# A change to a kernel

A Trainium2 kernel in Tile. Each change is traced through the code before it is run; then its result is given, and at the end why.

## The inputs

From the reference program:

~~~python
D_MODEL = 1024
BATCH = 1
SEQ = 2048
DEPTH = 1
DEC_BATCH = 8
DEC_SEQ = 1
PAST_LEN = 8192
PAGE_SIZE = 128
HEAD_DIM = 64
ATT_HEADS = 8
KV_HEADS = 4
GROUP = ATT_HEADS // KV_HEADS
ATT_WIDTH = ATT_HEADS * HEAD_DIM
KV_WIDTH = KV_HEADS * HEAD_DIM
IDX_HEADS = 8
IDX_DIM = 32
TOPK = 256
POOL_WINDOWS = (2, 4, 8, 16)
N_POOL_GROUPS = 4
POOL_GROUP_DIM = 64
POOL_WIDTH = N_POOL_GROUPS * POOL_GROUP_DIM
POOL_STATE = 15
MEM_HEADS = 4
MEM_WIDTH = MEM_HEADS * HEAD_DIM
N_MEM = 256
MIX_WIDTH = ATT_WIDTH + POOL_WIDTH + MEM_WIDTH
D_FF = 2816
CONV_WIDTH = 3
NUM_BUCKETS = 32
MAX_DISTANCE = 2048
QB = 128
EPS = 1e-6
IN_SIZES = (ATT_WIDTH, KV_WIDTH, KV_WIDTH, IDX_HEADS * IDX_DIM, IDX_DIM, IDX_HEADS, POOL_WIDTH, MEM_WIDTH)
N_IN = sum(IN_SIZES)
kernel_name = 'hymba_dsa_pool_memory_decoder_step'
~~~

The reference program's inputs, by name, type and shape:

~~~text
x_prompt: float32 [1, 2048, 1024]
x_sample: float32 [8, 1, 1024]
mem_prompt: float32 [1, 256, 1024]
cache_k: float32 [1, 640, 128, 4, 64]
cache_v: float32 [1, 640, 128, 4, 64]
cache_idx_k: float32 [1, 640, 128, 32]
cache_mem_k: float32 [1, 8, 256, 4, 64]
cache_mem_v: float32 [1, 8, 256, 4, 64]
state_pool: float32 [1, 8, 15, 256]
state_conv: float32 [1, 8, 2, 5632]
page_table: int32 [8, 64]
rel_bias: float32 [32, 8]
norm1_g: float32 [1, 1024]
w_in: float32 [1, 1024, 1832]
q_norm_g: float32 [1, 64]
k_norm_g: float32 [1, 64]
mem_norm_g: float32 [1, 1024]
w_mem_kv: float32 [1, 1024, 512]
mq_norm_g: float32 [1, 64]
mk_norm_g: float32 [1, 64]
w_pool: float32 [1, 4, 64, 64]
pool_scale: float32 [1, 256]
w_out: float32 [1, 1024, 1024]
norm2_g: float32 [1, 1024]
w_up: float32 [1, 1024, 5632]
conv_w: float32 [1, 3, 5632]
conv_b: float32 [1, 5632]
w_down: float32 [1, 2816, 1024]
~~~

## The kernel

This version passes the check below. Parts that the changes do not touch are left out, as marked.

~~~python
import math
from contextlib import ExitStack
import numpy as np
import concourse.bass as bass
import concourse.tile as tile
from concourse import mybir
from concourse._compat import with_exitstack
F32 = mybir.dt.float32
F32R = mybir.dt.float32r
BF = mybir.dt.bfloat16
I32 = mybir.dt.int32
U32 = mybir.dt.uint32
AF = mybir.ActivationFunctionType
OP = mybir.AluOpType
AX = mybir.AxisListType
PSUM = bass.MemoryType.PSUM
DRAM = bass.MemoryType.DRAM
EPS = 1e-6
BIG = 2.0 ** 100
FMAX = float(np.finfo(np.float32).max)
TQ = 128
S = 2048
NB = S // TQ
D = 1024
KC = D // 128
NS = 8
HD = 64
FF = 2816
NF = FF // 128
TABW = 2176
MAGIC = float(0x5F3759DF)
TGT = 252.5
ITERS = 9
GROUPS = (((2, 3, 4, 5), (9, 8, 7, 6)), ((10, 11, 12), (15, 14, 13)))
COLS = [b for g in GROUPS for half in g for b in half]
def search_consts():
    from statistics import NormalDist
    nd = NormalDist()
    o = np.zeros((128, 5, len(COLS)), np.float32)
    for j, b in enumerate(COLS):
        for p in range(128):
            n = b * TQ + p + 1
            z = nd.inv_cdf(1.0 - TGT / n)
            lo, hi = z - 0.8, z + 0.8
            o[p, :, j] = z, lo, hi, n * (1.0 - nd.cdf(lo)) - TGT, n * (1.0 - nd.cdf(hi)) - TGT
    return o
def consts():
    return {"onehot": bias_onehot(), "search": search_consts()}
def bias_onehot():
    d = np.arange(2048)
    large = 16 + np.floor(np.log(np.maximum(d, 1) / 16.0) / math.log(128.0) * 16.0 + 1e-9).astype(np.int64)
    b = np.where(d < 16, d, np.minimum(large, 31))
    o = np.zeros((32, TABW), np.float32)
    o[b, 2047 - d] = 1.0
    return o
@with_exitstack
def tile_decoder(ctx, tc, I, O, C, dbg=None, upto=99):
# ... lines 58 to 61 left out
    def pool(name, bufs=1, side="left", stack=ctx, **kw):
        if "space" not in kw:
            kw["reuse_waits"] = "tile"
        return stack.enter_context(tc.tile_pool(name=name, bufs=bufs, side=side, **kw))
# ... lines 66 to 68 left out
    ident = cst.tile([128, 128], F32, name="ident")
# ... lines 70 to 72 left out
    flip = cst.tile([128, 128], F32, name="flip")
# ... lines 74 to 76 left out
    negJ = cst.tile([128, 128], BF, name="negJ")
    nc.vector.tensor_scalar(negJ, flip, -BIG, None, op0=OP.mult)
    comb = cst.tile([128, 2, 128], F32, name="comb")
# ... lines 80 to 84 left out
    lom = cst.tile([128, 1], F32, name="lom")
    his = cst.tile([128, 1], F32, name="his")
# ... lines 87 to 89 left out
    vcol = cst.tile([128, 32], F32, name="vcol")
    convc = cst.tile([128, 4, NF * 2], F32, name="convc")
    with tc.tile_pool(name="vps", bufs=1, space=PSUM) as vps, tc.tile_pool(name="vsb", bufs=1) as vsb:
        vrow = vsb.tile([128, 128], F32, name="vrow")
# ... lines 94 to 99 left out
        for nm in ("q_norm_g", "mq_norm_g"):
# ... lines 101 to 103 left out
        pv = vps.tile([128, 128], F32, name="pv")
        nc.tensor.transpose(pv, vrow, ident)
        nc.vector.tensor_copy(vcol, pv[:, 0:32])
        crow = vsb.tile([NF * 2, 4, 128], F32, name="crow")
# ... lines 108 to 110 left out
        pc = vps.tile([128, 4, NF * 2], F32, name="pc")
# ... lines 112 to 118 left out
    qg8 = cst.tile([128, 2], F32, name="qg8")
    nc.vector.tensor_scalar(qg8, vcol[:, 26:28], HD ** -0.5, None, op0=OP.mult)
    def bcast_rows(dst, src, n, p=128):
        dma(dst, bass.AP(tensor=src.tensor, offset=src.offset, ap=[[0, p], [1, n]]))
    kgb = cst.tile([128, 64], F32, name="kgb")
    bcast_rows(kgb, I["k_norm_g"], 64)
    mkgb = cst.tile([128, 64], F32, name="mkgb")
    bcast_rows(mkgb, I["mk_norm_g"], 64)
    tab_d = dram.tile([8, TABW], F32, name="tab_d")
    btab_d = dram.tile([2048, 8], F32, name="btab_d")
    qh_d = dram.tile([4, 128, S], F32, name="qh_d")
    ql_d = dram.tile([4, 128, S], F32, name="ql_d")
    mqh_d = dram.tile([2, 128, S], F32, name="mqh_d")
    mql_d = dram.tile([2, 128, S], F32, name="mql_d")
    mix_d = dram.tile([8, 128, S], F32, name="mix_d")
    x1_d = dram.tile([S + NS, D], F32, name="x1_d")
    hh_d = dram.tile([KC, 128, S + NS], F32, name="hh_d")
    hl_d = dram.tile([KC, 128, S + NS], F32, name="hl_d")
    snew_d = dram.tile([NS, 1], F32, name="snew_d")
    nflag_d = dram.tile([NS, 1], F32, name="nflag_d")
    crow_d = dram.tile([512, 132], F32, name="crow_d")
    s_iq_d = dram.tile([NS, 256], F32, name="s_iq_d")
    s_B_d = dram.tile([NS, 296], F32, name="s_B_d")
    s_mq_d = dram.tile([NS, 256], F32, name="s_mq_d")
    s_q_d = dram.tile([NS, 512], F32, name="s_q_d")
    with tc.tile_pool(name="bps", bufs=2, space=PSUM) as bps, tc.tile_pool(name="bsb", bufs=1) as bsb:
        oh = bsb.tile([32, TABW], F32, name="oh")
        dma(oh, C["onehot"])
        rb = bsb.tile([32, 8], F32, name="rb")
        dma(rb, I["rel_bias"])
        tsb = bsb.tile([8, TABW], F32, name="tsb")
        for c0 in range(0, TABW, 512):
            n = min(512, TABW - c0)
            p = bps.tile([8, 512], F32, name="ptab")
# ... lines 153 to 155 left out
        p = bps.tile([128, 16, 8], F32, name="pbt")
        for c in range(16):
            nc.tensor.matmul(p[:, c, :], oh[:, 128 * c:128 * c + 128], rb, start=True, stop=True)
        bsbt = bsb.tile([128, 16, 8], F32, name="bsbt")
        nc.vector.tensor_copy(bsbt, p)
        dma(btab_d.rearrange("(c p) h -> p c h", p=128), bsbt)
    def rsqrt(ss, p, n, scale, eng=None):
        v = eng or nc.vector
        x = small.tile([128, n], F32, name=f"rsx{n}", bufs=2)
        y = small.tile([128, n], F32, name=f"rsy{n}", bufs=2)
        a = small.tile([128, n], F32, name=f"rsa{n}", bufs=2)
# ... lines 167 to 173 left out
        return y
    def split_psum(ps, hi, lo):
        nc.scalar.activation(hi, ps, AF.Copy)
        nc.vector.tensor_tensor(lo, ps, hi.bitcast(F32), op=OP.subtract)
    def split_w(pool_, raw, hi, lo, g):
        nc.scalar.activation(hi, raw, AF.Copy, scale=g)
        nc.vector.scalar_tensor_tensor(lo, raw, g, hi.bitcast(F32), op0=OP.mult, op1=OP.subtract)
# ... lines 181 to 183 left out
    def load_x_T(b, xpool, xps, sq=None):
        p = TQ if b < NB else NS
        xt = xpool.tile([128, D], F32, name="xt")
        dma(xt[:p], xp[b * TQ:b * TQ + TQ] if b < NB else xs)
        if sq is not None:
            junk = xpool.tile([128, D], mybir.dt.uint8, name="xjunk", bufs=1)
            nc.scalar.activation(junk[:p], xt[:p], AF.Square, accum_out=sq[:p])
        xh, xl = [], []
        for half in range(2):
            xh.append(xpool.tile([128, 4, 128], F32R, name="xh", bufs=3))
            xl.append(xpool.tile([128, 4, 128], F32R, name="xl", bufs=2))
            px = xps.tile([128, 4, 128], F32, name="tp")
# ... lines 196 to 199 left out
        return p, lambda k: xh[k // 4][:, k % 4, :p], lambda k: xl[k // 4][:, k % 4, :p]
    def project(p, xh, xl, outs):
        for k in range(KC):
            for ps, wh, wl in outs:
                nc.tensor.matmul(ps, xh(k), wh(k), start=(k == 0), stop=False)
                nc.tensor.matmul(ps, xh(k), wl(k), start=False, stop=False)
            for ps, wh, wl in outs:
                nc.tensor.matmul(ps, xl(k), wh(k), start=False, stop=(k == KC - 1))
    def head_rms(ps, p, nh, rst, wp, tag):
        sq = wp.tile([128, 8 if tag in "qk" else nh, HD], F32, name="hsq", bufs=1)[:, :nh]
        nc.scalar.activation(sq[:p], ps, AF.Square, scale=rst)
        ss = small.tile([128, nh], F32, name=f"{tag}ss")
        nc.vector.tensor_reduce(ss[:p], sq[:p], axis=AX.X, op=OP.add)
        y = rsqrt(ss[:p], p, nh, 1.0 / HD)
        nc.vector.tensor_scalar(y, y, rst, None, op0=OP.mult)
        o = wp.tile([128, nh, HD], F32, name=f"{tag}n", bufs=1 if nh > 4 else 2)
        nc.vector.tensor_tensor(o[:p], ps, y[:, :, None].to_broadcast([p, nh, HD]), op=OP.mult)
        return o
    rst = cst.tile([128, NB + 1], F32, name="rst")
    keep = pool("keep")
    s_mix = keep.tile([128, 8, NS], F32, name="s_mix")
    wpool = keep.tile([128, 2, 128], F32, name="wpool")
# ... lines 222 to 225 left out
    sgain = keep.tile([NS, 2, HD], F32, name="sgain")
# ... lines 227 to 232 left out
    sc = {b: scp.tile([128, (b + 1) * TQ], F32, name=f"sc{b}") for b in COLS}
    tp_ = pool("tp_", side="right", stack=scst)
    srch = tp_.tile([128, 5, nb], F32, name="srch")
    dma(srch, C["search"])
    ssum = tp_.tile([128, 2, nb], F32, name="ssum")
    nc.vector.memset(ssum, 0.0)
    ssq = tp_.tile([128, nb], F32, name="ssq")
    junkA = tp_.tile([128, S], mybir.dt.uint8, name="junkA")
    junkD = tp_.tile([128, S], mybir.dt.uint8, name="junkD")
    with ExitStack() as st:
# ... lines 243 to 245 left out
        NA = 552
        HA = NA // 2
        wAh = ap_.tile([128, KC, NA], F32R, name="wAh")
        wAl = ap_.tile([128, KC, NA], F32R, name="wAl")
        for k in range(KC):
            for c in range(0, NA, HA):
                raw = ap2.tile([128, HA], F32, name="wraw")
                dma(raw, w_in[k * 128:k * 128 + 128, 1024 + c:1024 + c + HA])
                split_w(ap2, raw, wAh[:, k, c:c + HA], wAl[:, k, c:c + HA], g1(k))
        wrec = ap_.tile([128, 2, 16], F32, name="wrec")
        nc.gpsimd.iota(wrec, pattern=[[0, 2], [1, 16]], base=1, channel_multiplier=0,
                       allow_small_or_imprecise_dtypes=True)
        wlast = ap_.tile([128, 2, 1], F32, name="wlast")
# ... lines 259 to 263 left out
        ikst = ap_.tile([128, S], F32R, name="ikst")
        uT = None
        def windows(u, n, name):
            w = 15 + n
            a = ap_.tile([128, 2, w], F32, name=name + "a")
            c = ap_.tile([128, 2, w], F32, name=name + "b")
            G = nc.gpsimd.tensor_tensor
            G(a[:, :, 1:w], u[:, :, 1:w], u[:, :, 0:w - 1], op=OP.add)
            G(c[:, :, 3:w], a[:, :, 3:w], a[:, :, 1:w - 2], op=OP.add)
            nc.gpsimd.tensor_copy(a[64:128, 0, 15:w], c[64:128, 0, 15:w])
            G(a[:, 1, 7:w], c[:, 1, 7:w], c[:, 1, 3:w - 4], op=OP.add)
            G(c[:, 1, 15:w], a[:, 1, 15:w], a[:, 1, 7:w - 8], op=OP.add)
            nc.gpsimd.tensor_copy(a[64:128, 1, 15:w], c[64:128, 1, 15:w])
            return a[:, :, 15:w]
        def pool_map(u, n, first, name, put):
            s = windows(u, n, name)
            z = ap_.tile([128, 2, n], F32, name=name + "z")
# ... lines 281 to 286 left out
            for c in range(2):
                pp = aps.tile([128, 512], F32, name="pj")
                nc.tensor.matmul(pp[:, :n], wpool[:, c, :], z[:, c, :], start=True, stop=True)
                put(c, pp[:, :n])
        for b in range(NB + 1):
            sq = small.tile([128, 1], F32, name="xsq")
# ... lines 293 to 296 left out
            pA = aps.tile([128, HA], F32, name="pj")
            pB = aps.tile([128, HA], F32, name="pj")
            project(p, xh, xl, [(pA[:p], lambda k: wAh[:, k, 0:HA], lambda k: wAl[:, k, 0:HA]),
                                (pB[:p], lambda k: wAh[:, k, HA:], lambda k: wAl[:, k, HA:])])
            z = ap2.tile([128, NA], F32, name="zA")
# ... lines 302 to 312 left out
            pt = aps.tile([128, 2, 128], F32, name="tp")
            for j in range(2):
                nc.tensor.transpose(pt[:, j, :], z[:, 296 + 128 * j:424 + 128 * j], ident)
            if b % 2 == 0:
                old, uT = uT, ap2.tile([128, 2, 15 + 256], F32, name="uT")
# ... lines 318 to 323 left out
            if b % 2 == 1:
                t0 = q0 - 128
                def put(c, ps):
                    o = ap2.tile([128, 256], F32, name="po")
                    nc.scalar.activation(o, ps, AF.Copy, scale=psc(c))
                    dma(mix_d[4 + c, :, t0:t0 + 256], o)
                pool_map(uT, 256, b == 1, "pw", put)
            ikd = ap2.tile([128, 4, 32], F32, name="ikd")
            nc.gpsimd.tensor_copy(ikd, z[:, None, 256:288].to_broadcast([128, 4, 32]))
            pt = aps.tile([128, 2, 128], F32, name="tp")
# ... lines 334 to 339 left out
            iws = small.tile([128, 8], F32, name="iws")
            nc.vector.tensor_scalar(iws, z[:, 288:296], 8 ** -0.5, None, op0=OP.mult)
            iqst = []
            for half in range(2):
                iqd = ap2.tile([128, 4, 4, 32], F32, name="iqd")
                src = z[:, 128 * half:128 * half + 128].rearrange("p (h o d) -> p h o d", o=1, d=32)
                nc.gpsimd.tensor_copy(iqd, src.to_broadcast([128, 4, 4, 32]))
                pt = aps.tile([128, 4, 128], F32, name="tp")
                for j in range(4):
                    nc.tensor.transpose(pt[:, j, :], iqd[:, j], ident)
                dst = ap2.tile([128, 4, 128], F32R, name="iqst", bufs=3)
# ... lines 351 to 353 left out
            N = (b + 1) * TQ
            ng = (N + 1023) // 1024
            G = N // ng
# ... lines 357 to 359 left out
            for h in range(8):
                for g in range(ng):
                    ps = aps.tile([128, 1024], F32, name="isc")
# ... lines 363 to 366 left out
                    rl = ap2.tile([128, 1024], F32, name="rl", bufs=3)
# ... lines 368 to 386 left out
    with ExitStack() as st:
# ... lines 388 to 390 left out
        wBh = bp.tile([128, KC, 1280], F32R, name="wBh")
        wBl = bp.tile([128, KC, 1280], F32R, name="wBl")
        for k in range(KC):
            for c in range(0, 1280, 256):
                raw = bp2.tile([128, 256], F32, name="wraw")
# ... lines 396 to 398 left out
        for b in range(NB + 1):
            p, xh, xl = load_x_T(b, bp2, bps)
            rs = rst[:p, b:b + 1]
            z = bp2.tile([128, 20, HD], F32, name="zB")
            zf = z.rearrange("p h d -> p (h d)")
            pq = [bps.tile([128, 512], F32, name="pj", bufs=3) for _ in range(3)]
# ... lines 405 to 410 left out
            ss = small.tile([128, 16], F32, name="hss")
            for i in range(2):
                sq = bp2.tile([128, 8, HD], F32, name="hsq", bufs=1)
# ... lines 414 to 430 left out
            pt = bps.tile([128, 4, 128], F32, name="tp")
            for j in range(4):
                nc.tensor.matmul(pt[:, j, :], zf[:, 128 * j:128 * j + 128], flip, start=True, stop=True)
            qh = bp2.tile([128, 4, 128], F32R, name="qh", bufs=1)
            ql = bp2.tile([128, 4, 128], F32R, name="ql", bufs=1)
# ... lines 436 to 439 left out
            pt = bps.tile([128, 2, 128], F32, name="tp")
            for j in range(2):
                nc.tensor.transpose(pt[:, j, :], zf[:, 768 + 128 * j:896 + 128 * j], ident)
            mqh = bp2.tile([128, 2, 128], F32R, name="mqh", bufs=1)
            mql = bp2.tile([128, 2, 128], F32R, name="mql", bufs=1)
# ... lines 445 to 452 left out
    kst = kvp.tile([128, 4, S], F32R, name="kst")
    nsel = [kvp.tile([128, (b + 1) * TQ], BF, name=f"nsel{b}") for b in range(NB)]
    tps = pool("tps", side="right", stack=scst, space=PSUM)
    tq = pool("tq", bufs=2, side="right", stack=scst)
    V = nc.vector
# ... lines 458 to 461 left out
    ones = tp_.tile([128, 1], F32, name="ones")
    V.memset(ones, 1.0)
    i8 = tp_.tile([128, 8], F32, name="i8")
    nc.gpsimd.iota(i8, pattern=[[1, 8]], base=1, channel_multiplier=0, allow_small_or_imprecise_dtypes=True)
    def choose(gi):
        cd, ca = GROUPS[gi]
        blocks = list(cd) + list(ca)
        n, nd = len(blocks), len(cd)
        j0 = COLS.index(blocks[0])
        sl = slice(j0, j0 + n)
        T = lambda nm, dt=F32, k=None: tp_.tile([128, n] if k is None else [128, k, n], dt, name=f"{nm}{gi}")
        rn, hn = T("rn"), T("hn")
        for i, b in enumerate(blocks):
            V.memset(rn[:, i:i + 1], 1.0 / ((b + 1) * TQ))
            V.memset(hn[:, i:i + 1], (b + 1) * TQ / 2.0 - TGT)
        mean, var, sd, a = T("mean"), T("var"), T("sd"), T("a")
        V.tensor_tensor(mean, ssum[:, 0, sl], ssum[:, 1, sl], op=OP.add)
        V.tensor_tensor(mean, mean, rn, op=OP.mult)
        V.tensor_tensor(var, ssq[:, sl], rn, op=OP.mult)
        V.tensor_tensor(a, mean, mean, op=OP.mult)
        V.tensor_tensor(var, var, a, op=OP.subtract)
        V.tensor_scalar(var, var, 1e-20, None, op0=OP.max)
        V.tensor_scalar(sd.bitcast(I32), var.bitcast(I32), -0.5, MAGIC, op0=OP.mult, op1=OP.add)
        for _ in range(2):
            V.tensor_tensor(a, var, sd, op=OP.mult)
            V.scalar_tensor_tensor(a, a, -0.5, sd, op0=OP.mult, op1=OP.mult)
            V.scalar_tensor_tensor(sd, a, 1.5, sd, op0=OP.add, op1=OP.mult)
        V.tensor_tensor(sd, sd, var, op=OP.mult)
        cur, lo, hi, df = T("cur", k=2), T("lo", k=2), T("hi", k=2), T("df", k=2)
        for t, z in ((cur, 0), (lo, 1), (hi, 2)):
            V.tensor_tensor(t[:, 0], srch[:, z, sl], sd, op=OP.mult)
            V.tensor_tensor(t[:, 0], t[:, 0], mean, op=OP.add)
        V.tensor_copy(lo[:, 1], srch[:, 3, sl])
        V.tensor_copy(hi[:, 1], srch[:, 4, sl])
        nT, cnt, g, pg, ng_, png, nok = T("nT"), T("cnt"), T("g"), T("pg"), T("ng"), T("png"), T("nok")
        V.memset(pg, 0.0)
        V.memset(png, 0.0)
        th, r = cur[:, 0], cur[:, 1]
        for it in range(ITERS):
            V.tensor_scalar(nT[:, nd:], th[:, nd:], -1.0, None, op0=OP.mult)
            for i, b in enumerate(blocks):
                N = (b + 1) * TQ
# ... lines 504 to 528 left out
            V.tensor_scalar(nok, nok, 3.6 ** 2, None, op0=OP.is_gt)
            V.copy_predicated(th, nok.bitcast(I32), a)
            g, pg, ng_, png = pg, g, png, ng_
        V.tensor_scalar(r, r, -1.0, 256.0 - TGT, op0=OP.mult, op1=OP.add)
        keep8 = tp_.tile([128, n, 8], F32, name=f"keep{gi}")
        V.tensor_tensor(keep8, r[:, :, None].to_broadcast([128, n, 8]), i8[:, None, :].to_broadcast([128, n, 8]), op=OP.is_ge)
        V.tensor_scalar(keep8, keep8, 2.0, -1.0, op0=OP.mult, op1=OP.add)
        V.tensor_scalar(keep8, keep8, FMAX, None, op0=OP.mult)
        for i, b in enumerate(blocks):
            N = (b + 1) * TQ
            tm = tq.tile([128, S], F32, name="tm")[:, :N]
            V.tensor_scalar(tm, sc[b], th[:, i:i + 1], -FMAX, op0=OP.is_ge, op1=OP.mult)
            nc.gpsimd.tensor_tensor(tm, tm, sc[b], op=OP.add)
            m8 = tp_.tile([128, 8], F32, name="m8", bufs=2)
# ... lines 543 to 547 left out
        V.tensor_tensor(a, cnt, nT, op=OP.not_equal)
        bad = tp_.tile([128, 1], F32, name=f"bad{gi}")
        V.tensor_reduce(bad, a, axis=AX.X, op=OP.max)
        pf = tps.tile([1, 1], F32, name="pf")
        nc.tensor.matmul(pf, bad, ones, start=True, stop=True)
        fi = tp_.tile([1, 1], I32, name=f"fi{gi}")
        V.tensor_copy(fi, pf)
        rv = nc.values_load(fi[0:1, 0:1], engines=[mybir.EngineType.DVE], min_val=0, max_val=128)
        kp, pb, msk, cand = T("kp", I32), T("pb", I32), T("msk", I32), T("cand", I32)
        with tc.If(rv > 0):
            def count(thr, op):
                for i, b in enumerate(blocks):
                    V.tensor_scalar(junkD[:, :(b + 1) * TQ], sc[b], thr(i), 0.0, op0=op, op1=OP.add,
                                    accum_out=cnt[:, i:i + 1])
# ... lines 562 to 574 left out
            for i, b in enumerate(blocks):
                N = (b + 1) * TQ
                v = thr[:, i:i + 1]
                for c in range(0, N, 1024):
                    w = min(1024, N - c)
                    x = sc[b][:, c:c + w]
                    eq = tq.tile([128, S], F32, name="tm")
                    rk = tq.tile([128, S], F32, name="tm")
                    V.tensor_scalar(eq[:, :w], x, v, None, op0=OP.is_equal)
                    V.tensor_tensor_scan(rk[:, :w], ones.to_broadcast([128, w]), eq[:, :w],
                                         g[:, i:i + 1] if c else 0.0, op0=OP.mult, op1=OP.add)
                    V.tensor_copy(g[:, i:i + 1], rk[:, w - 1:w])
                    V.scalar_tensor_tensor(eq[:, :w], rk[:, :w], cnt[:, i:i + 1], eq[:, :w], op0=OP.is_lt, op1=OP.mult)
                    V.scalar_tensor_tensor(nsel[b][:, c:c + w], x, v, eq[:, :w], op0=OP.is_le, op1=OP.subtract)
    for gi in range(len(GROUPS)):
        choose(gi)
    with ExitStack() as st:
        kp2 = pool("kp2", bufs=2, stack=st)
        kps = pool("kps", bufs=2, stack=st, space=PSUM)
        for b in range(0, NB, 2):
            kr = kp2.tile([128, 2, 256], F32, name="kr")
            dma(kr, k_p[0, 0, b * TQ:b * TQ + 256].rearrange("(c p) h d -> p c (h d)", p=128))
            pt = kps.tile([128, 2, 2, 128], F32, name="ktp")
# ... lines 598 to 605 left out
    if "nsel" in dbg:
        with tc.tile_pool(name="dbgp", bufs=1) as dp:
            for b in range(NB):
                t = dp.tile([128, S], F32, name="dbgt")
# ... lines 610 to 617 left out
    mkst = mkp.tile([128, 4, 256], F32R, name="mkst")
    mvst = mkp.tile([128, 2, 4, 128], F32R, name="mvst")
    with ExitStack() as st:
        mp = pool("mp", bufs=1, stack=st)
        mps = pool("mps", bufs=2, stack=st, space=PSUM)
        mw = mp.tile([128, KC, 512], F32, name="mw")
# ... lines 624 to 626 left out
        for m in range(2):
            xt = mp.tile([128, D], F32, name="mxt")
            dma(xt, I["mem_prompt"][0, m * 128:m * 128 + 128])
            sq = small.tile([128, 1], F32, name="msq")
            junk = mp.tile([128, D], BF, name="mjunk")
            nc.scalar.activation(junk, xt, AF.Square, accum_out=sq)
            mr = rsqrt(sq, 128, 1, 1.0 / D)
            xT = mp.tile([128, KC, 128], F32, name="mxT")
            for half in range(2):
                px = mps.tile([128, 4, 128], F32, name="mtp")
# ... lines 637 to 640 left out
            pk = mps.tile([128, 512], F32, name="mpk")
# ... lines 642 to 646 left out
            mv = mp.tile([128, 4, HD], F32, name="mv", bufs=2)
# ... lines 648 to 651 left out
            pt = mps.tile([128, 2, 128], F32, name="mtp")
# ... lines 653 to 658 left out
    with ExitStack() as st:
        mp = pool("mp2", bufs=2, stack=st)
        mps = pool("mps2", bufs=1, stack=st, space=PSUM)
        for b2 in range(NB // 2):
            q0 = b2 * 256
            qa = mp.tile([128, 4, 256], F32R, name="mqa", bufs=1)
            qb = mp.tile([128, 4, 256], F32R, name="mqb", bufs=1)
# ... lines 666 to 671 left out
            for i in range(2):
                s4 = mps.tile([128, 4, 256], F32, name="ms4")
# ... lines 674 to 676 left out
                mx = small.tile([128, 4], F32, name="mmx")
                nc.vector.tensor_reduce(mx, s4, axis=AX.X, op=OP.max)
                nc.vector.tensor_scalar(mx, mx, -1.0, None, op0=OP.mult)
                e = mp.tile([128, 4, 256], F32, name="me")
                sm = small.tile([128, 4], F32, name="msm")
# ... lines 682 to 687 left out
            for h in range(4):
                pt = mps.tile([128, 2, 256], F32, name="mpt", bufs=2)
# ... lines 690 to 692 left out
                ph = mp.tile([128, 2, 256], F32R, name="mph")
                pl = mp.tile([128, 2, 256], F32R, name="mpl")
                split_psum(pt, ph, pl)
                px = mps.tile([128, 256], F32, name="mpx")
# ... lines 697 to 699 left out
                x = mp.tile([128, 256], F32, name="mx")
                nc.scalar.activation(x, px, AF.Copy)
                xs_.append(x)
                if h % 2:
                    po = mps.tile([128, 256], F32, name="mpo")
                    for j in range(2):
                        nc.tensor.matmul(po, comb[:, j, :], xs_[h - 1 + j], start=(j == 0), stop=(j == 1))
                    o = mp.tile([128, 256], F32, name="mo")
# ... lines 708 to 712 left out
    vst = vpp.tile([128, NB, 4, 128], F32R, name="vst")
    with tc.tile_pool(name="vrp", bufs=2) as vrp:
        for q in range(4):
            vr = vrp.tile([128, 4, 4, HD], F32, name="vr")
# ... lines 717 to 720 left out
    with ExitStack() as st:
# ... lines 722 to 724 left out
        for g in range(4):
            R = []
            for j in range(2):
                r = rp.tile([128, S], F32, name="R")
# ... lines 729 to 731 left out
            for b in range(NB):
                q0 = b * TQ
                if b % 2 == 0:
                    qa = wp.tile([128, 2, 256], F32R, name="qa")
                    qb = wp.tile([128, 2, 256], F32R, name="qb")
# ... lines 737 to 741 left out
                N = (b + 1) * TQ
                ng = (N + 1023) // 1024
                G = N // ng
# ... lines 745 to 747 left out
                for j in range(2):
                    t = wp.tile([128, S], F32, name="t", bufs=4)
                    mx = small.tile([128, 2], F32, name="amx")
                    sm = small.tile([128, 1], F32, name="asm")
                    for i in range(ng):
                        ps = wps.tile([128, 1024], F32, name="as")
# ... lines 754 to 772 left out
                px = wps.tile([128, 256], F32, name="ax", bufs=1)
                for k in range(0, b + 1, 2):
                    kk = min(2, b + 1 - k)
                    pt = wps.tile([128, 2, 256], F32, name="apt")
# ... lines 777 to 779 left out
                    ph = wp.tile([128, 2, 256], F32R, name="ph", bufs=3)
                    pl = wp.tile([128, 2, 256], F32R, name="pl", bufs=3)
# ... lines 782 to 785 left out
                x = wp.tile([128, 2, 128], F32, name="x")
                nc.scalar.activation(x, px.rearrange("p (j t) -> p j t", j=2)[:, :, ::-1], AF.Copy)
                po = wps.tile([128, 128], F32, name="apo", bufs=1)
                for j in range(2):
                    nc.tensor.matmul(po, comb[:, j, :], x[:, j, :], start=(j == 0), stop=(j == 1))
                o = wp.tile([128, 128], F32, name="ao")
# ... lines 792 to 799 left out
    with ExitStack() as st:
# ... lines 801 to 804 left out
        V = nc.vector
        pti = sp.tile([128, 4], I32, name="pti")
        pt_ = I["page_table"]
        dma(pti, bass.AP(tensor=pt_.tensor, offset=pt_.offset, ap=[[1, 128], [128, 4]]))
        ptf = sp.tile([128, 4], F32, name="ptf")
        V.tensor_copy(ptf, pti)
        gidx = sp.tile([128, 4, 4], I32, name="gidx")
        for q in range(4):
            V.tensor_scalar(gidx[:, :, q], ptf, 4.0, float(q), op0=OP.mult, op1=OP.add)
        iqr = sp.tile([64, 32], F32, name="iqr")
        dma(iqr, s_iq_d.rearrange("b (h d) -> (b h) d", d=32))
        iqd = sp.tile([64, 4, 32], F32, name="siqd")
        V.tensor_copy(iqd, iqr[:, None, :].to_broadcast([64, 4, 32]))
        pz = sps.tile([128, 512], F32, name="sa")
        nc.tensor.transpose(pz[:, 0:64], iqd, ident[:64, :64])
        Z = sp.tile([128, 4, 128], F32, name="Z")
# ... lines 821 to 825 left out
        wB = sp.tile([128, 4, 8], F32, name="wB")
# ... lines 827 to 831 left out
        sS = sp.tile([128, 4, 129], F32, name="sS")
        V.memset(sS[:, :, 128:129], -FMAX)
        iq8 = sp.tile([NS, 8, 32], F32, name="iq8")
        dma(iq8, s_iq_d.rearrange("b (h d) -> b h d", d=32))
        B8 = sp.tile([NS, 296], F32, name="B8")
        dma(B8, s_B_d)
        V.tensor_tensor(iq8, iq8, B8[:, None, 0:32].to_broadcast([NS, 8, 32]), op=OP.mult)
        sn = sp.tile([NS, 8], F32, name="sn")
        V.tensor_reduce(sn, iq8, axis=AX.X, op=OP.add)
        V.tensor_scalar(sn, sn, 32 ** -0.5, 0.0, op0=OP.mult, op1=OP.max)
        V.scalar_tensor_tensor(sn, sn, 8 ** -0.5, B8[:, 32:40], op0=OP.mult, op1=OP.mult)
        sn1 = sp.tile([NS, 1], F32, name="sn1")
        V.tensor_reduce(sn1, sn, axis=AX.X, op=OP.add)
# ... lines 845 to 849 left out
        for c in range(4):
            for q in range(4):
                G = sp2.tile([128, 1024], F32, name="G", bufs=3)
                nc.gpsimd.indirect_dma_start(out=G, out_offset=None, in_=ckv,
                                             in_offset=bass.IndirectOffsetOnAxis(ap=gidx[:, c, q:q + 1].bitcast(U32), axis=0))
                for u in range(2):
                    pt = sps.tile([128, 4, 128], F32, name="sa")
                    for i in range(4):
                        nc.tensor.transpose(pt[:, i, :], G[:, u * 512 + i * 128:u * 512 + i * 128 + 128], ident)
                    Tg = sp2.tile([128, 4, 128], F32, name="Tg")
                    V.tensor_copy(Tg, pt)
                    pss = sps.tile([128, 4, 128], F32, name="sb")
                    for i in range(4):
                        nc.tensor.matmul(pss[:, i, :], Tg[:, i, :], Z[:, c, :], start=True, stop=True)
                    rl = sp2.tile([128, 4, 32], F32, name="srl")
# ... lines 865 to 870 left out
        bones = sp.tile([128, 128], F32, name="bones")
# ... lines 872 to 874 left out
        tri = sp.tile([128, 128], F32, name="tri")
        nc.gpsimd.affine_select(tri, bones, pattern=[[1, 128]], compare_op=OP.is_gt, fill=0.0, base=0,
                                channel_multiplier=-1)
        ge = sp.tile([128, 4, 129], F32, name="ge")
        cn = sp.tile([128, 4], F32, name="scn")
        kp, pb, msk, cand = (sp.tile([128, 4], I32, name=n) for n in ("skp", "spb", "smsk", "scand"))
        def total(thr, op):
            V.tensor_tensor(ge, sS, thr[:, :, None].to_broadcast([128, 4, 129]), op=op)
            V.tensor_reduce(cn, ge, axis=AX.X, op=OP.add)
            p = sps.tile([128, 512], F32, name="sb")
            nc.tensor.matmul(p[:, 0:4], bones, cn, start=True, stop=True)
            return p[:, 0:4]
        V.memset(cand, 0)
        V.tensor_scalar(kp, total(cand.bitcast(F32), OP.is_ge), 255.5, None, op0=OP.is_lt)
        V.tensor_scalar(pb, kp, 31, None, op0=OP.logical_shift_left)
        V.tensor_scalar(msk, pb, 31, 0x7FFFFFFF, op0=OP.arith_shift_right, op1=OP.bitwise_and)
# ... lines 891 to 894 left out
        V.tensor_tensor(cand, pb, msk, op=OP.bitwise_xor)
        thr = cand.bitcast(F32)
        m = sp.tile([128, 4], F32, name="sm")
        V.tensor_scalar(m, total(thr, OP.is_gt), -1.0, 256.5, op0=OP.mult, op1=OP.add)
        eq = sp.tile([128, 4, 129], F32, name="seq")
        V.tensor_tensor(eq, sS, thr[:, :, None].to_broadcast([128, 4, 129]), op=OP.is_equal)
        cs = sp.tile([128, 4, 132], F32, name="scs")
        on = sp.tile([128, 1], F32, name="son")
        V.memset(on, 1.0)
        def prefix(src):
            for c in range(4):
                V.tensor_tensor_scan(cs[:, c, 0:129], on.to_broadcast([128, 129]), src[:, c, :], 0.0, op0=OP.mult, op1=OP.add)
            V.tensor_copy(cn, cs[:, :, 128])
            p = sps.tile([128, 512], F32, name="sb")
            nc.tensor.matmul(p[:, 0:4], tri, cn, start=True, stop=True)
            return p[:, 0:4]
        V.tensor_tensor(m, m, prefix(eq), op=OP.subtract)
        for c in range(4):
            V.scalar_tensor_tensor(eq[:, c, :], cs[:, c, 0:129], m[:, c:c + 1], eq[:, c, :], op0=OP.is_lt, op1=OP.mult)
        V.tensor_tensor(ge, ge, eq, op=OP.add)
        off = sp.tile([128, 4], F32, name="soff")
# ... lines 916 to 921 left out
        po = sps.tile([128, 4, 128], F32, name="sa")
        for c in range(4):
            nc.tensor.matmul(po[:, c, :], off[:, c:c + 1].to_broadcast([128, 128]), ident, start=True, stop=True)
        slot = sp.tile([128, 2], F32, name="slot")
        nc.gpsimd.iota(slot, pattern=[[128, 2]], base=0, channel_multiplier=1, allow_small_or_imprecise_dtypes=True)
        page = sp.tile([128, 2, NS], F32, name="page")
        rk = sp.tile([128, 2, NS], F32, name="srk")
        pov = po.rearrange("p c (e g) -> p (c e) g", e=2)
        le = sp.tile([128, NS, 64], F32, name="sle")
# ... lines 931 to 937 left out
        ib = sp.tile([128, NS], F32, name="ib")
        nc.gpsimd.iota(ib, pattern=[[64, NS]], base=0, channel_multiplier=0, allow_small_or_imprecise_dtypes=True)
        ci_ = sp.tile([128, 2, NS], I32, name="ci_")
        V.tensor_tensor(ci_, page, ib[:, None, :].to_broadcast([128, 2, NS]), op=OP.add)
        keyf = sp.tile([128, 2, NS], F32, name="keyf")
        phys = sp.tile([128, 2, NS], F32, name="phys")
        for u in range(2):
            for b in range(NS):
                cr = sp2.tile([128, 132], F32, name="cr", bufs=4)
# ... lines 947 to 951 left out
        isnew = sp.tile([128, 2, NS], F32, name="isnew")
        V.tensor_scalar(isnew, keyf, 127.5, -BIG, op0=OP.is_gt, op1=OP.mult)
        fi = sp.tile([128, 2, NS], F32, name="fi")
        V.tensor_scalar(fi, keyf, 127.0, None, op0=OP.min)
        row = sp.tile([128, 2, NS], I32, name="row")
        V.scalar_tensor_tensor(row, phys, 128.0, fi, op0=OP.mult, op1=OP.add)
        bi = sp.tile([128, 2, NS], I32, name="bi")
        V.scalar_tensor_tensor(fi, page, 128.0, keyf, op0=OP.mult, op1=OP.add)
        V.tensor_scalar(fi, fi, float(past - 2047), 0.0, op0=OP.subtract, op1=OP.max)
        V.tensor_scalar(bi, fi, 2047.0, None, op0=OP.min)
        kf = I["cache_k"][0].rearrange("n k h d -> (n k) (h d)")
        vf = I["cache_v"][0].rearrange("n k h d -> (n k) (h d)")
        L = sp.tile([128, 2, NS, 8], F32, name="L")
        Lb = sp.tile([128, 2, NS, 8], F32, name="Lb")
        Vg = sp.tile([128, NS, 2, 256], F32, name="Vg")
        for b in range(NS):
            qb = sp2.tile([128, 4, 2, HD], F32, name="sqb")
            src = s_q_d[b:b + 1, :]
            dma(qb.rearrange("p a j d -> p (a j d)"), bass.AP(tensor=src.tensor, offset=src.offset, ap=[[0, 128], [1, 512]]))
            for u in range(2):
                ix = lambda t: bass.IndirectOffsetOnAxis(ap=t[:, u, b:b + 1].bitcast(U32), axis=0)
                Kg = sp2.tile([128, 4, HD], F32, name="Kg")
# ... lines 974 to 976 left out
                for j in range(2):
                    pr = sp2.tile([128, 4, HD], F32, name="spr")
                    V.tensor_tensor(pr, Kg, qb[:, :, j, :], op=OP.mult)
                    V.tensor_reduce(L[:, u, b, j::2], pr, axis=AX.X, op=OP.add)
        V.tensor_tensor(L, L, Lb, op=OP.add)
        V.tensor_tensor(L, L, isnew[:, :, :, None].to_broadcast([128, 2, NS, 8]), op=OP.add)
        q64 = sp.tile([64, HD], F32, name="q64")
        dma(q64, s_q_d.rearrange("b (h d) -> (b h) d", d=HD))
        k64 = sp.tile([64, HD], F32, name="k64")
        dma(k64, bass.AP(tensor=k_s.tensor, offset=k_s.offset, ap=[[HD, 32], [0, 2], [1, HD]]))
        nf = sp.tile([64, 1], F32, name="nf")
        dma(nf, bass.AP(tensor=nflag_d.tensor, offset=nflag_d[:, :].offset, ap=[[1, NS], [0, 8], [1, 1]]))
        nbias = sp.tile([64, 1], F32, name="nbias")
        src = btab_d[2047:2048, :]
        dma(nbias, bass.AP(tensor=src.tensor, offset=src.offset, ap=[[0, NS], [1, 8], [1, 1]]))
        V.tensor_tensor(q64, q64, k64, op=OP.mult)
        ln = sp.tile([64, 1], F32, name="ln")
        V.tensor_reduce(ln, q64, axis=AX.X, op=OP.add)
        V.tensor_tensor(ln, ln, nbias, op=OP.add)
        V.tensor_scalar(nf, nf, 1.0, BIG, op0=OP.subtract, op1=OP.mult)
        V.tensor_tensor(ln, ln, nf, op=OP.add)
        def soft(Lt, n, w, nh):
            mx = sp.tile([n, 1], F32, name="smx")
            V.tensor_reduce(mx, Lt, axis=AX.X, op=OP.max)
            V.tensor_scalar(mx, mx, -1.0, None, op0=OP.mult)
            su = sp.tile([n, 1], F32, name="ssu")
            nc.scalar.activation(Lt, Lt, AF.Exp, bias=mx, accum_out=su)
            V.reciprocal(su, su)
            V.tensor_scalar(Lt, Lt, su, None, op0=OP.mult)
        def to_rows(L_, nh, name, w):
            n = NS * nh
            p = sps.tile([128, 512], F32, name="sa")
            for u in range(2):
                nc.tensor.transpose(p[:n, u * 128:u * 128 + 128], L_[:, u].rearrange("p b h -> p (b h)"), ident)
            Lt = sp.tile([n, w], F32, name=name)
            V.tensor_copy(Lt[:, 0:256], p[:n, 0:256])
            return Lt
        def to_slots(Lt, nh, name):
            n = NS * nh
            p = sps.tile([128, 512], F32, name="sa")
            for u in range(2):
                nc.tensor.transpose(p[:, u * n:u * n + n], Lt[:, u * 128:u * 128 + 128], ident[:n, :n])
            P = sp.tile([128, 2, NS, nh], F32, name=name)
            V.tensor_copy(P.rearrange("p u b h -> p (u b h)"), p[:, 0:2 * n])
            return P
# ... lines 1022 to 1024 left out
        PT = to_slots(Lt, 8, "PT")
        pr = sps.tile([128, 512], F32, name="sb")
        nc.tensor.transpose(pr[:1, 0:64], Lt[:, 256:257], ident[:64, :64])
        prow = sp.tile([1, 64], F32, name="prow")
        V.tensor_copy(prow, pr[:1, 0:64])
        vrow_ = sp.tile([1, NS * 256], F32, name="vnew")
        dma(vrow_, v_s.rearrange("l b t h d -> l (b t h d)"))
        pO = sps.tile([64, NS, 4, 2], F32, name="so", bufs=1)
# ... lines 1033 to 1042 left out
        L4 = sp.tile([128, 2, NS, 4], F32, name="L4")
        Vm = sp.tile([128, NS, 2, 256], F32, name="Vg")
        for b in range(NS):
            qb = sp2.tile([128, 4, HD], F32, name="smqb")
            src = s_mq_d[b:b + 1, :]
            dma(qb.rearrange("p a d -> p (a d)"), bass.AP(tensor=src.tensor, offset=src.offset, ap=[[0, 128], [1, 256]]))
            Km = sp2.tile([128, 2, 4, HD], F32, name="Km")
# ... lines 1050 to 1056 left out
        PM = to_slots(Lm, 4, "PM")
        pM = sps.tile([64, NS, 4], F32, name="so", bufs=1)
# ... lines 1059 to 1065 left out
        sr = sp.tile([120, 256], F32, name="sr")
        dma(sr, I["state_pool"][0].rearrange("b t c -> (b t) c"))
        ue = sp.tile([128, 2, NS, 16], F32, name="ue")
        pu = sps.tile([128, 512], F32, name="sa")
# ... lines 1070 to 1074 left out
        z = sp.tile([128, 2, NS], F32, name="sz")
# ... lines 1076 to 1079 left out
        pz = sps.tile([128, 512], F32, name="sb")
# ... lines 1081 to 1085 left out
    with ExitStack() as st:
# ... lines 1087 to 1089 left out
        woh = op_.tile([128, KC, D], F32R, name="woh")
        wol = op_.tile([128, KC, D], F32R, name="wol")
        for k in range(KC):
            raw = ow.tile([128, D], F32, name="oraw")
            dma(raw, I["w_out"][0, k * 128:k * 128 + 128])
            split_psum(raw, woh[:, k, :], wol[:, k, :])
        for b in range(NB + 1):
            p = TQ if b < NB else NS
            q0 = b * TQ
            if b < NB:
                mt = ow.tile([128, KC, 128], F32, name="mt")
# ... lines 1101 to 1103 left out
            mh = ow.tile([128, KC, 128], F32R, name="mh")
            ml = ow.tile([128, KC, 128], F32R, name="ml")
            split_psum(mt, mh[:, :, :p], ml[:, :, :p])
            xt = ow.tile([128, D], F32, name="oxt")
            dma(xt[:p], xp[q0:q0 + TQ] if b < NB else xs)
            py = ops.tile([128, D], F32, name="opy")
# ... lines 1110 to 1117 left out
            x1 = ow.tile([128, D], F32, name="x1")
            nc.vector.tensor_tensor(x1[:p], py[:p], xt[:p], op=OP.add)
            dma(x1_d[q0:q0 + p], x1[:p])
            sq = small.tile([128, 1], F32, name="osq")
            hn = ow.tile([128, D], F32, name="hn")
# ... lines 1123 to 1125 left out
            hh = ow.tile([128, KC, 128], F32R, name="hh")
            hl = ow.tile([128, KC, 128], F32R, name="hl")
            for half in range(2):
                ph = ops.tile([128, 4, 128], F32, name="oph")
# ... lines 1130 to 1140 left out
    NG = 2
    with ExitStack() as st:
        fp = pool("fp", stack=st)
        cw = lambda j, c: convc[:, j, c:c + 1]
        scb = fp.tile([128, NS, 2 * NF], F32, name="scb")
        with tc.tile_pool(name="sv", bufs=1) as sv, tc.tile_pool(name="svps", bufs=2, space=PSUM) as svps:
            scv = sv.tile([128, NS, 2, 2 * NF], F32, name="scv")
# ... lines 1148 to 1150 left out
            for r0 in range(0, nrow, 128):
                n = min(128, nrow - r0)
                srow = sv.tile([128, 128], F32, name="srow", bufs=2)
                dma(srow[:n], flat[r0:r0 + n])
                pt = svps.tile([128, 128], F32, name="svt")
                nc.tensor.transpose(pt[:, :n], srow[:n], ident[:n, :n])
                nc.vector.tensor_copy(svf[:, r0:r0 + n], pt[:, :n])
            sct = sv.tile([128, NS, 2 * NF], F32, name="sct")
# ... lines 1159 to 1167 left out
        ups = fp.tile([128, NS, 2 * NF], F32, name="ups")
        upp = fp.tile([128, 2, 2 * NF], F32, name="upp")
        bounds = [0, 768, 1408, 2048]
        for ci in range(3):
# ... lines 1172 to 1175 left out
            C = 2 + n + ns
            n0 = (C // 2 + 1) // 2 * 2
            o = 512 - n0
            hh = fp.tile([128, KC, 776], F32R, name="fhh")
            hl = fp.tile([128, KC, 776], F32R, name="fhl")
# ... lines 1181 to 1188 left out
            for r0, p in blocks:
                y = fp.tile([128, D], F32, name="yacc", bufs=7)
# ... lines 1191 to 1193 left out
            for f in range(NF):
                wr = f2.tile([128, KC, 2, 128], F32, name="wr")
# ... lines 1196 to 1198 left out
                uh = f2.tile([128, KC, 2, 128], F32R, name="uh")
                ul = f2.tile([128, KC, 2, 128], F32R, name="ul")
                for k in range(KC):
                    split_w(f2, wr[:, k], uh[:, k], ul[:, k], g2(k))
                dr = f2.tile([128, D], F32, name="dr")
                dma(dr, I["w_down"][0, f * 128:f * 128 + 128])
                dh = f3.tile([128, D], F32R, name="dh")
                dl = f3.tile([128, D], F32R, name="dl")
                split_psum(dr, dh, dl)
                ct = []
                for j in range(2):
                    fc = j * NF + f
                    pu = fps.tile([128, 1024], F32, name="upg" if j == 0 else "upv")
# ... lines 1212 to 1217 left out
                    c_ = f2.tile([128, 768], F32, name=f"ct{j}")
# ... lines 1219 to 1233 left out
                ah = f3.tile([128, 768], F32R, name="ah")
                al = f3.tile([128, 768], F32R, name="al")
                split_psum(ct[0][:, :m], ah[:, :m], al[:, :m])
                acts.append((ah, al, dh, dl))
                if len(acts) == NG or f == NF - 1:
                    for (r0, p), y in zip(blocks, yacc):
                        py = fps.tile([128, D], F32, name="py", bufs=2)
# ... lines 1241 to 1256 left out
        pt = fps.tile([128, 1024], F32, name="upg")
        nc.tensor.transpose(pt[:4 * NF, 0:128], upp, ident)
        o = fp.tile([128, 128], F32, name="cpo")
        nc.vector.tensor_copy(o[:4 * NF], pt[:4 * NF, 0:128])
        dma(conv_p[0, 0].rearrange("j (f c) -> (j f) c", c=128), o[:4 * NF])
        for q in range(4):
            pt = fps.tile([128, 1024], F32, name="upg")
            nc.tensor.transpose(pt[:4 * NF, 0:128], ups[:, 2 * q:2 * q + 2, :], ident)
            o = fp.tile([128, 128], F32, name="cpo")
# ... lines 1266 to 1268 left out
_INS = ["x_prompt", "x_sample", "mem_prompt", "cache_k", "cache_v", "cache_idx_k", "cache_mem_k", "cache_mem_v",
# ... lines 1270 to 1272 left out
_OUTS = [(1, 2048, 1024), (8, 1, 1024), (1, 1, 2048, 4, 64), (1, 1, 2048, 4, 64), (1, 1, 2048, 32), (1, 1, 15, 256),
         (1, 1, 2, 5632), (1, 1, 256, 4, 64), (1, 1, 256, 4, 64), (1, 8, 1, 4, 64), (1, 8, 1, 4, 64), (1, 8, 1, 32),
         (1, 8, 15, 256), (1, 8, 2, 5632)]
def kernel(**inputs):
# ... lines 1277 to 1280 left out
    for name in _INS:
        a = np.ascontiguousarray(inputs[name])
        arrays[f"in_{name}_dram"] = a
        ins[name] = nc.dram_tensor(f"in_{name}_dram", a.shape, mybir.dt.from_np(a.dtype), kind="ExternalInput").ap()
    cs = {}
    for name, a in consts().items():
        arrays[f"in_{name}_dram"] = a
        cs[name] = nc.dram_tensor(f"in_{name}_dram", a.shape, F32, kind="ExternalInput").ap()
    outs = [nc.dram_tensor(f"out_{i}_dram", s, F32, kind="ExternalOutput").ap() for i, s in enumerate(_OUTS)]
    with tile.TileContext(nc) as tc:
        tile_decoder(tc, ins, outs, cs)
    r = run_bass_kernel_spmd(nc, [arrays], core_ids=[0])
    return tuple(r.results[0][f"out_{i}_dram"] for i in range(len(_OUTS)))
~~~

## The check

Each version is built for the chip and then run in the instruction-level simulator with its race detector on. The run must end, and the outputs must be finite and agree with the reference within bounds. A version can fail by a data race, a semaphore race, a deadlock, NaN or inf, wrong values, a read of memory that it has not written, or a refusal by the build. The simulator fills memory that was never written with NaN and refuses most reads of bytes that still belong to an earlier tile. Tile gives a tile its slot at its first write; tiles of one tag take their slots in the order in which the code first writes them, while other ready work may be reordered; a deadlock over slots is found when the kernel is built.

## Change 1, to the kernel above

~~~diff
--- before.py
+++ after.py
@@ -31,8 +31,9 @@
 MAGIC = float(0x5F3759DF)
 TGT = 252.5
 ITERS = 9
-GROUPS = (((2, 3, 4, 5), (9, 8, 7, 6)), ((10, 11, 12), (15, 14, 13)))
-COLS = [b for g in GROUPS for half in g for b in half]
+BY_V, BY_S = (2, 3, 4, 5, 6, 7, 9, 10, 11, 12), (8, 13, 14, 15)
+COLS = BY_V + BY_S
+CTX = {"schedule_with_timeline_sim": True}
 def search_consts():
     from statistics import NormalDist
     nd = NormalDist()
@@ -463,21 +464,18 @@
     V.memset(ones, 1.0)
     i8 = tp_.tile([128, 8], F32, name="i8")
     nc.gpsimd.iota(i8, pattern=[[1, 8]], base=1, channel_multiplier=0, allow_small_or_imprecise_dtypes=True)
-    def choose(gi):
-        cd, ca = GROUPS[gi]
-        blocks = list(cd) + list(ca)
-        n, nd = len(blocks), len(cd)
-        j0 = COLS.index(blocks[0])
-        sl = slice(j0, j0 + n)
-        T = lambda nm, dt=F32, k=None: tp_.tile([128, n] if k is None else [128, k, n], dt, name=f"{nm}{gi}")
+    def choose():
+        blocks = COLS
+        n, nd = len(blocks), len(BY_V)
+        T = lambda nm, dt=F32, k=None: tp_.tile([128, n] if k is None else [128, k, n], dt, name=nm)
         rn, hn = T("rn"), T("hn")
         for i, b in enumerate(blocks):
             V.memset(rn[:, i:i + 1], 1.0 / ((b + 1) * TQ))
             V.memset(hn[:, i:i + 1], (b + 1) * TQ / 2.0 - TGT)
         mean, var, sd, a = T("mean"), T("var"), T("sd"), T("a")
-        V.tensor_tensor(mean, ssum[:, 0, sl], ssum[:, 1, sl], op=OP.add)
+        V.tensor_tensor(mean, ssum[:, 0], ssum[:, 1], op=OP.add)
         V.tensor_tensor(mean, mean, rn, op=OP.mult)
-        V.tensor_tensor(var, ssq[:, sl], rn, op=OP.mult)
+        V.tensor_tensor(var, ssq[:], rn, op=OP.mult)
         V.tensor_tensor(a, mean, mean, op=OP.mult)
         V.tensor_tensor(var, var, a, op=OP.subtract)
         V.tensor_scalar(var, var, 1e-20, None, op0=OP.max)
@@ -489,10 +487,10 @@
         V.tensor_tensor(sd, sd, var, op=OP.mult)
         cur, lo, hi, df = T("cur", k=2), T("lo", k=2), T("hi", k=2), T("df", k=2)
         for t, z in ((cur, 0), (lo, 1), (hi, 2)):
-            V.tensor_tensor(t[:, 0], srch[:, z, sl], sd, op=OP.mult)
+            V.tensor_tensor(t[:, 0], srch[:, z], sd, op=OP.mult)
             V.tensor_tensor(t[:, 0], t[:, 0], mean, op=OP.add)
-        V.tensor_copy(lo[:, 1], srch[:, 3, sl])
-        V.tensor_copy(hi[:, 1], srch[:, 4, sl])
+        V.tensor_copy(lo[:, 1], srch[:, 3])
+        V.tensor_copy(hi[:, 1], srch[:, 4])
         nT, cnt, g, pg, ng_, png, nok = T("nT"), T("cnt"), T("g"), T("pg"), T("ng"), T("png"), T("nok")
         V.memset(pg, 0.0)
         V.memset(png, 0.0)
@@ -530,7 +528,7 @@
             V.copy_predicated(th, nok.bitcast(I32), a)
             g, pg, ng_, png = pg, g, png, ng_
         V.tensor_scalar(r, r, -1.0, 256.0 - TGT, op0=OP.mult, op1=OP.add)
-        keep8 = tp_.tile([128, n, 8], F32, name=f"keep{gi}")
+        keep8 = tp_.tile([128, n, 8], F32, name="keep")
         V.tensor_tensor(keep8, r[:, :, None].to_broadcast([128, n, 8]), i8[:, None, :].to_broadcast([128, n, 8]), op=OP.is_ge)
         V.tensor_scalar(keep8, keep8, 2.0, -1.0, op0=OP.mult, op1=OP.add)
         V.tensor_scalar(keep8, keep8, FMAX, None, op0=OP.mult)
@@ -546,11 +544,11 @@
             V.tensor_scalar(nsel[b], tm, -0.75 * FMAX, 0.0, op0=OP.is_gt, op1=OP.add, accum_out=cnt[:, i:i + 1])
             V.memset(nT[:, i:i + 1], (b + 1) * TQ - 256.0)
         V.tensor_tensor(a, cnt, nT, op=OP.not_equal)
-        bad = tp_.tile([128, 1], F32, name=f"bad{gi}")
+        bad = tp_.tile([128, 1], F32, name="bad")
         V.tensor_reduce(bad, a, axis=AX.X, op=OP.max)
-        pf = tps.tile([1, 1], F32, name="pf")
+        pf = tps.tile([1, 1], F32, name="p")
         nc.tensor.matmul(pf, bad, ones, start=True, stop=True)
-        fi = tp_.tile([1, 1], I32, name=f"fi{gi}")
+        fi = tp_.tile([1, 1], I32, name="fi")
         V.tensor_copy(fi, pf)
         rv = nc.values_load(fi[0:1, 0:1], engines=[mybir.EngineType.DVE], min_val=0, max_val=128)
         kp, pb, msk, cand = T("kp", I32), T("pb", I32), T("msk", I32), T("cand", I32)
@@ -586,8 +584,7 @@
                     V.tensor_copy(g[:, i:i + 1], rk[:, w - 1:w])
                     V.scalar_tensor_tensor(eq[:, :w], rk[:, :w], cnt[:, i:i + 1], eq[:, :w], op0=OP.is_lt, op1=OP.mult)
                     V.scalar_tensor_tensor(nsel[b][:, c:c + w], x, v, eq[:, :w], op0=OP.is_le, op1=OP.subtract)
-    for gi in range(len(GROUPS)):
-        choose(gi)
+    choose()
     with ExitStack() as st:
         kp2 = pool("kp2", bufs=2, stack=st)
         kps = pool("kps", bufs=2, stack=st, space=PSUM)
@@ -1287,7 +1284,7 @@
         arrays[f"in_{name}_dram"] = a
         cs[name] = nc.dram_tensor(f"in_{name}_dram", a.shape, F32, kind="ExternalInput").ap()
     outs = [nc.dram_tensor(f"out_{i}_dram", s, F32, kind="ExternalOutput").ap() for i, s in enumerate(_OUTS)]
-    with tile.TileContext(nc) as tc:
+    with tile.TileContext(nc, **CTX) as tc:
         tile_decoder(tc, ins, outs, cs)
     r = run_bass_kernel_spmd(nc, [arrays], core_ids=[0])
     return tuple(r.results[0][f"out_{i}_dram"] for i in range(len(_OUTS)))
~~~

### Trace

1. The hunks, in order.
- Constants: `GROUPS` goes; `BY_V` (10 blocks), `BY_S` (4 blocks) and `CTX` come. `COLS` becomes a tuple in a new order.
- `choose`: the argument `gi`, the names `cd`, `ca`, `j0`, `sl` and the suffix on the `tp_` tags go. Widths change from 8 and 6 columns to 14.
- `ssum`, `ssq` and `srch` are read over all columns.
- `keep{gi}`, `bad{gi}`, `fi{gi}` become `keep`, `bad`, `fi`; the PSUM tag `pf` becomes `p`.
- Two calls become one, so one `tc.If` remains.
- `TileContext` takes `schedule_with_timeline_sim=True`.

2. Does the new order cover the same blocks? The old list was 2,3,4,5,9,8,7,6,10,11,12,15,14,13. The new one is 2,3,4,5,6,7,9,10,11,12 and 8,13,14,15. Both hold 2 to 15 once each, 14 in all. `sc = {b: ... for b in COLS}` therefore makes the same 14 tiles, of (b+1)*512 bytes per partition; only the placement order changes.

3. Do the constants follow the order? `search_consts` fills `o[p, :, j]` with `enumerate(COLS)`. Column 0 is block 2, column 6 is block 9, column 10 is block 8, column 13 is block 15. `choose` enumerates `blocks = COLS`, so column i carries the same block. The host array is [128, 5, 14], and `dma(srch, C["search"])` fills `srch` of [128, 5, nb]. The definition of `nb` is left out; the passing shape already needs `len(COLS)`, which is still 14.

4. Could a tuple break a use of the old list? The printed uses are `len`, `enumerate` and iteration, which a tuple supports; so are `.index` and `in`. The lines that store `ssum` and `ssq` are left out; the printed code shows both starting at zero by `V.memset`-type writes, and their per-block column writer is not guessed at.

5. Shapes. `ssum[:, 0]` from [128, 2, 14] is [128, 14]; `ssq[:]` is [128, 14]; `srch[:, z]` from [128, 5, 14] is [128, 14]; `t[:, 0]` from [128, 2, 14] is [128, 14]. `lo[:, 1]` and `srch[:, 3]` match as well. All operands are fp32 in SBUF at partition 0, on VectorE, so legality and the quadrant rule raise nothing new.

6. First writes under the new names. `rn` and `hn` get one memset per column for i = 0 to 13, before `V.tensor_tensor(mean, mean, rn, ...)`. For i = 0 the block is 2, so `rn` is 1/384; for i = 6 it is 9, 1/1280; for i = 13 it is 15, 1/2048. `pg` and `png` are memset whole. `nT` gets only columns 10 to 13 in the loop, by `nT[:, nd:]` with nd = 10; the selection loop then memsets each `nT[:, i:i + 1]` before `V.tensor_tensor(a, cnt, nT, op=OP.not_equal)`. `cnt` gets each column there through `accum_out`. That read is covered.

7. The iteration body is left out (lines 504 to 528). It needs names that survive: `blocks`, `nd`, `n`, `b`, `i` and the tiles do. Whether it also names something removed cannot be seen. The printed statements act column by column, so widening from 8 or 6 to 14 lets no column influence another before `bad`.

8. Do merged tags collide? Tags in `tp_` are now `rn hn mean var sd a cur lo hi df nT cnt g pg ng png nok kp pb msk cand keep bad fi`, beside `srch ssum ssq junkA junkD ones i8 m8`. None repeats, and each but `m8` is allocated once because `choose()` runs once. The later `fi`, `kp` and `a`-like names belong to other pools, such as `sp`. No slot is recycled, so there is no release to wait for.

9. Space. A plain T pair was 32 + 24 bytes and is now 56; a k=2 pair was 64 + 48 and is now 112; `keep` was 256 + 192 and is now 448. With padding to 32 bytes the pairs are 64, 128 and 448 both ways. `bad` and `fi` halve. SBUF does not grow. PSUM tag `p` is one bank, as `pf` was.

10. The matmul and branch. `bad` is the row maximum of 0 or 1 over 14 columns; `nc.tensor.matmul(pf, bad, ones, start=True, stop=True)` sums 128 rows, at most 128, inside `max_val=128`. The group opens with start, which the Trainium skill gives as clearing the bits of its zero region. `fi` is written by `V.tensor_copy(fi, pf)` before `values_load` on DVE. One failing row now sends all 14 blocks to the fallback, where the printed loops run over `blocks` and rewrite every `nsel[b]`.

11. Does the fallback still fit its slots? Each 1024-column piece takes `eq` then `rk` from tag `tm`, two slots. Block 2 has N = 384 and one piece, block 9 has N = 1280 and two (1024, 256), block 15 has two of 1024. A pair's last read is the `nsel` write ending the piece, and the next pair is first written after it on the same engine. No pair needs a third slot at once.

12. Selection scratch: `tm` rotates through two slots, `m8` through two, each first written in block order. The trip from column 9 (block 12) to column 10 (block 8) only changes `N` from 1664 to 1152, inside the [128, 2048] tile. GpSimd's add on `tm` touches SBUF only.

13. Engine split: `junkD` serves the VectorE counts and `junkA` is there for the other side; four blocks give 1152+1792+1920+2048 = 6912 columns against 10 x 128 per unit for 85 units less, a timing matter. The sentence's last count is loose: VectorE blocks hold 3+4+5+6+7+8+10+11+12+13 = 79 units, 10112 columns. Neither affects correctness.

14. The scheduling option: can a different order break a dependency? Semaphores and slot waits derive from recorded accesses, and one tag's first writes keep code order. The printed code shows no hand-made ordering in the changed region. How the builder treats the keyword is not visible, nor does the Trainium skill say; a slot deadlock under a new order remains possible but has no line behind it.

15. Weighing: no certain fault emerges. The riskiest new access is the full-width read of `ssum`, `ssq` and `srch` against the reordered columns, closed for the constants by `for j, b in enumerate(COLS)` matching `blocks = COLS`. Residual risk sits in the new scheduling order and in the left-out body. The forecast is that the check will be passed.

Verdict before the run: it passes the check (chance of passing: 75 in 100).

### Result

The version passed the check.

## Why change 1 passed

A near version deadlocked:

~~~text
DeadlockException: Deadlock detected!
Tile {nm}_6295 (needed by I-6297, InstMemset from kernel.py::474) is waiting for a slot of tag '{nm}' (without tag= or offset=, a tile's tag is its name) of pool 'tp_' (bufs=1); all of that tag's slots are held by {nm}_6294.
If the tiles on a line above must be live at the same time, raise bufs= for their tag or give some of them another tag.
  line 1287, in kernel: with tile.TileContext(nc, **CTX) as tc:
~~~

From that version to this one:

~~~diff
--- before.py
+++ after.py
@@ -468,5 +468,5 @@
         blocks = COLS
         n, nd = len(blocks), len(BY_V)
-        T = lambda nm, dt=F32, k=None: tp_.tile([128, n] if k is None else [128, k, n], dt, name="{nm}")
+        T = lambda nm, dt=F32, k=None: tp_.tile([128, n] if k is None else [128, k, n], dt, name=nm)
         rn, hn = T("rn"), T("hn")
         for i, b in enumerate(blocks):
@@ -486,5 +486,5 @@
             V.scalar_tensor_tensor(sd, a, 1.5, sd, op0=OP.add, op1=OP.mult)
         V.tensor_tensor(sd, sd, var, op=OP.mult)
-        cur, lo, hi, df = T("cur", k=2), T("lo", k=2), T("hi", k=2), T("d", k=2)
+        cur, lo, hi, df = T("cur", k=2), T("lo", k=2), T("hi", k=2), T("df", k=2)
         for t, z in ((cur, 0), (lo, 1), (hi, 2)):
             V.tensor_tensor(t[:, 0], srch[:, z], sd, op=OP.mult)
~~~

The change drops `gi` from the `T` lambda, so its tile names had to be rewritten, and a tile without `tag=` or `offset=` takes its name as its tag; the message states that rule. `tp_` has one buffer per tag unless a tile passes its own `bufs=`, as `m8` does. The line that keeps the case right is `name=nm`, which gives `rn`, `hn`, `mean` and the rest a tag each. The near version had `name="{nm}"`, plain text without the `f`, so every tile from `T` shared one tag with one slot.

Its message says `{nm}_6295`, needed by an `InstMemset`, waits while `{nm}_6294` holds the slot. These are likely `hn` and `rn`: the loop writes `rn[:, i:i + 1]` and then `hn[:, i:i + 1]`, while `rn` still has further columns to receive and is read in `V.tensor_tensor(mean, mean, rn, op=OP.mult)`. `rn` cannot be released before `hn` gets a slot, so the wait never ends and the build stops.

With one call of `choose`, each printed `T` name occurs once, so none waits for another. Column order is the other risk: `search_consts` enumerates `COLS`, and `blocks = COLS` keeps column i on the same block.

On a chip. No chip run of this version is shown, and a pass in the simulator leaves that open.

The trace in hindsight. Step 8 decided it: it listed the tags from `T` and found none repeating, the property the near version lost.

Step 4 is false: "both starting at zero by `V.memset`-type writes". Printed is only `nc.vector.memset(ssum, 0.0)`; no memset of `ssq` is shown. Step 8's "No slot is recycled" does not hold for `m8`, which it lists: that has two slots over 14 blocks, as step 12 says. Step 13's "85 units" is 79, which it corrects itself.

Steps 4, 7 and 14 rested on left-out lines or on the scheduling keyword. The pass settles for this check that the build accepts `schedule_with_timeline_sim=True` without a slot deadlock and that the unseen loop body names nothing removed. Whether the fallback under `tc.If(rv > 0)` ran is not shown.

To carry over. When a helper that makes tiles has its name string rewritten, check that calls whose tiles must be live at the same time still yield distinct tags: where a tag has one buffer, two tiles sharing it deadlock when the first is still needed by an instruction that can only run after the second's first write.
